# A change to a kernel

A Trainium2 kernel in raw Bass. Each change is traced through the code before it is run; then its result is given, and at the end why.

## The inputs

From the reference program:

~~~python
D_MODEL = 1024
BATCH = 1
SEQ = 256
DEPTH = 2
N_GROUPS = 4
GROUP_HEADS = 4
GROUP_WIDTH = D_MODEL // N_GROUPS
HEAD_DIM = GROUP_WIDTH // GROUP_HEADS
MIX_WIDTH = N_GROUPS * GROUP_WIDTH
CONV_WIDTH = 3
RWKV_DECAY_RANK = 64
RWKV_ICLR_RANK = 64
RWKV_GATE_RANK = 128
RWKV_GN_EPS = 64e-5
RET_CHUNK = 128
MLA_Q_RANK = 384
MLA_KV_RANK = 128
MLA_NOPE = 64
MLA_ROPE = 32
MLA_V = 64
ATTN_BLOCK = 128
D_FF = 2816
ROPE_BASE = 10000.0
NORM_EPS = 1e-6
MAX_POS_OFFSET = 4096
IN_SPLITS = (
    GROUP_WIDTH, GROUP_WIDTH, GROUP_WIDTH,
    GROUP_WIDTH, GROUP_WIDTH, GROUP_WIDTH,
    RWKV_DECAY_RANK, RWKV_DECAY_RANK,
    RWKV_ICLR_RANK, RWKV_ICLR_RANK,
    RWKV_GATE_RANK,
    GROUP_WIDTH, GROUP_WIDTH, GROUP_WIDTH, GROUP_WIDTH,
    MLA_Q_RANK, MLA_KV_RANK + MLA_ROPE,
)
IN_WIDTH = sum(IN_SPLITS)
N_MIXERS = 2
N_POOL_LAYERS = (DEPTH + 1) // 2
N_DN_LAYERS = DEPTH // 2
RMS_EPS = 1e-6
POOL_WINDOWS = (2, 4, 8, 16)
POOL_GROUPS = len(POOL_WINDOWS)
DN_CONV = 4
def setup_inputs(seed=0):
    out = dict(first_inputs(seed))
    for name, value in second_inputs(seed + 1).items():
        if name != "x":
            out[name + "_2"] = value
    return out
def setup_inputs(seed=0):
    import zlib
    import numpy as np
    out = dict(_drawn_inputs(seed))
    spreads = {}
    factors = {'rwkv_w2_f': 22.199,
     'rwkv_w2_b': 8.0,
     'rwkv_a2_b': 2.682,
     'rwkv_k_k': 87.629,
     'rwkv_lnx_b': 5.166,
     'ret_gn_g': 3.316,
     'mla_q_a_norm': 8.0,
     'mla_kv_a_norm': 4.969,
     'moe_router_b_2': 5.485,
     'rwkv_k_a': 2.718,
     'rwkv_lnx_g': 2.687}
    for name, (base, spread) in spreads.items():
        noise = np.random.default_rng([zlib.crc32(name.encode()), seed]).standard_normal(out[name].shape)
        drawn = base * np.exp(spread * noise) if base else spread * noise
        out[name] = __import__('jax').numpy.asarray(drawn.astype(out[name].dtype))
    for name, factor in factors.items():
        out[name] = (out[name] * factor).astype(out[name].dtype)
    return out
~~~

## The kernel

This version passes the check below. Parts that the changes do not touch are left out, as marked.

~~~python
from contextlib import ExitStack
import numpy as np
import concourse.bass as bass
from concourse import mybir
F32 = mybir.dt.float32
F32R = mybir.dt.float32r
BF16 = mybir.dt.bfloat16
I32 = mybir.dt.int32
U32 = mybir.dt.uint32
ALU = mybir.AluOpType
ACT = mybir.ActivationFunctionType
AX = mybir.AxisListType
P = 128
D = 1024
C = D // P
S = 256
TT = S // P
DEPTH = 2
# ... lines 19 to 21 left out
FG = FF // GW
EG = EF // GW
E = 8
IN_W = 3488
# ... lines 26 to 32 stand in the diff
              ("rwkv_w0_b", 2), ("rwkv_a0_f", 2), ("rwkv_a0_b", 2), ("rwkv_k_k", 2), ("rwkv_k_a", 2),
              ("rwkv_r_k", 2), ("rwkv_lnx_g", 2), ("rwkv_lnx_b", 2), ("ret_gn_g", 2),
              ("mla_q_a_norm", 3), ("mla_kv_a_norm", 1)]
LV = {}
# ... lines 37 to 40 left out
NLV = _at
SECOND_VECS = [("final_norm", 8), ("norm_mix_g_2", 16), ("norm_ffn_g_2", 16), ("dn_norm_g_2", 1), ("dn_conv_w_2", 96)]
SV = {}
_at = 0
for _name, _n in SECOND_VECS:
    SV[_name] = _at
    _at += _n
NSV = _at
CONST = {}
_cw = 0
for _name, _n in [("ident", 128), ("small", 16), ("ones", 128), ("bdones", 128), ("stack", 64), ("low64", 6 * 64), ("up64", 6 * 64), ("strict_low64", 64), ("strict_up64", 64),
# ... lines 52 to 56 left out
SMALL = {"eps": 0, "gn_eps": 1, "half_pi": 2, "nope": 3, "zero": 4, "one": 5}
def constants():
# ... lines 59 to 64 left out
    put("ident", np.eye(P))
# ... lines 66 to 102 left out
    sm[:, SMALL["one"]] = 1.0
    put("small", sm)
    return c
def vectors(inputs):
    rows = [np.asarray(inputs[name])[l].reshape(n, P) for l in range(DEPTH) for name, n in LAYER_VECS]
# ... lines 108 to 114 left out
def pool_bands():
    t = np.arange(S)
    bands = np.zeros((P, 4, BAND_W), np.float32)
    for g, width in enumerate((2, 4, 8, 16)):
# ... lines 119 to 123 left out
FLAGS = ["arrived", "consts", "x_in", "vecs", "x_part", "sq_part", "mean", "root", "y_part", "scaled", "transposed", "norm_hi", "row_made", "row_taken",
         "xt_ready", "pos_in", "angles", "decay_in", "grow_in", "x_out"]
# ... lines 126 to 130 left out
               "rk_eMK", "rk_X", "rk_Xsb", "rk_wu", "rk_wsb", "rk_usb", "rk_h", "rk_gp", "rk_gsb", "rk_s",
               "rk_ssb", "rk_prodd", "rk_bonus", "rk_y", "rk_dev", "rk_sqd", "rk_yn", "rk_yT"]
SOLVE_FLAGS = ["sol_T0", "sol_T1", "sol_TT0", "sol_TT1", "sol_y0", "sol_y1", "sol_ysb0", "sol_ysb1", "sol_z0", "sol_z1"]
SECOND_FLAGS = ["pooled", "pool_u0", "pool_u", "pool_m", "pool_hi", "pool_w", "pool_r", "x_final", "narrow_in", "narrow_hi", "narrow_lo", "narrow_sum", "narrow_row", "narrow_done", "dn_z0", "dn_z", "dn_sp", "dn_tap", "dn_gc", "dn_eg",
# ... lines 135 to 141 stand in the diff
APART = ("rwkv", "dn_in", "dn_core")
SECOND_PLAN = ['pool', 'ffn3', 'dn_in', 'dn_core', 'dn_out', 'route', 'moe', 'final2']
def build(nc, a, out):
    with ExitStack() as ctx:
# ... lines 146 to 151 left out
        vec = sb("vec", [P, DEPTH * NLV + NSV])
        raw = sb("raw", [P, RAW, TILE])
        whi = sb("whi", [P, SPLIT, TILE], F32R)
        wlo = sb("wlo", [P, SPLIT, TILE], F32R)
        xboth = sb("xboth", [P, C, 2, S], F32R)
        xhi, xlo = xboth[:, :, 0, :], xboth[:, :, 1, :]
        hhi = sb("hhi", [P, 2, 2, S], F32R)
        hlo = sb("hlo", [P, 2, 2, S], F32R)
        work = sb("work", [P, WORK])
        U = sb("U", [P, 32, S])
        rope = sb("rope", [P, 4, S])
# ... lines 163 to 165 left out
        tiny = sb("tiny", [P, 128])
        dn_tiny = sb("dn_tiny", [P, 288])
        dn_rows = sb("dn_rows", [P, 16])
        nar = sb("nar", [P, C * 16])
# ... lines 170 to 172 left out
        idx_u = sb("idx_u", [P, TT, E], U32)
        zero = sb("zero", [P, HALF], BF16)
        ps = ctx.enter_context(nc.psum_tensor("ps", [P, 8, HALF], F32))
        def const(name, lo=0, n=None, p=P):
            s, w = CONST[name]
            return con[0:p, s + lo:s + lo + (w if n is None else n)]
        def small(name, p=P):
            return const("small", SMALL[name], 1, p)
# ... lines 181 to 186 left out
        far_landed = [sem(f"far_landed{i}") for i in range(FAR)]
        far_free = [sem(f"far_free{i}") for i in range(FAR)]
# ... lines 189 to 211 left out
        def take(eng, s, n=1):
            eng.wait_ge(s, n)
            eng.sem_clear(s)
# ... lines 215 to 217 left out
        def section_end_pool(pool):
            pool.wait_ge(f["arrived"], 3)
            pool.sem_clear(flag_range)
            for k in go.values():
                pool.sem_inc(k, 1)
        def raw_slot(n):
            return raw[:, n % RAW, :], raw_landed[n % RAW], raw_free[n % RAW]
        def load_tile(sp, n, src, slot_of=raw_slot):
            buf, landed, free_ = slot_of(n)
            take(sp, free_)
            sp.dma_start(buf[:, 0:src.shape[1] * src.shape[2]]
                         .rearrange("p (c f) -> p c f", c=src.shape[1]), src).then_inc(landed, 16)
        def load_apart(sp, n, src):
            take(sp, raw_free[n % RAW])
            dst = raw[:, n % RAW, :].rearrange("p (c a f) -> p c a f", c=C, a=2)
            for i in range(2):
                sp.dma_start(dst[:, :, i, :], src[:, :, 3 * i * P:(3 * i + 1) * P]).then_inc(raw_landed[n % RAW], 16)
        def cols(w, row0, col0, width=GW, blocks=C):
            return w[bass.ds(row0, blocks * P), bass.ds(col0, width)].rearrange("(c p) f -> p c f", p=P)
        def split_hi(act, n, width=TILE, landed=16, slot_of=raw_slot):
            buf, here, _ = slot_of(n)
            act.wait_ge(here, landed)
            act.sem_clear(here)
            act.copy(whi[:, n % SPLIT, 0:width], buf[:, 0:width]).then_inc(hi_ready[n % RAW], 1)
        def split_lo(dve, n, width=TILE, slot_of=raw_slot):
            buf, _, free_ = slot_of(n)
            dve.tensor_tensor(wlo[:, n % SPLIT, 0:width], buf[:, 0:width], whi[:, n % SPLIT, 0:width],
                              ALU.subtract).then_inc(split_ready[n % SPLIT], 1)
# ... lines 246 to 261 left out
        PARTS = [(t, s) for t in range(TT) for s in range(2)]
        def x_half(t, s):
            return x[:, t, s * HALF:(s + 1) * HALF]
        def squares_scalar(act, scratch=work[:, WORK - HALF:WORK]):
            act.activation(tiny[:, 72:73], small("one"), ACT.Sqrt)
            for i, (t, s) in enumerate(PARTS):
                act.wait_ge(f["x_part"], i + 1)
                if i == len(PARTS) - 1:
                    act.sem_clear(f["x_part"])
                act.activation(scratch, x_half(t, s), ACT.Square, scale=1.0 / 32,
                               accum_out=tiny[:, i:i + 1])
                act.drain().then_inc(f["sq_part"], 1)
                if i >= 2:
                    act.wait_ge(f["mean"], i - 1)
                    if i == len(PARTS) - 1:
                        act.sem_clear(f["mean"])
                    act.activation(tiny[:, 2 + i + 6:2 + i + 7], tiny[:, 2 + i:2 + i + 1], ACT.Sqrt).then_inc(f["root"], 1)
        def norm_scalar(act, gain, first, scratch=work[:, WORK - HALF:WORK]):
            squares_scalar(act, scratch)
            for c in range(C):
                act.wait_ge(f["transposed"], c + 1)
                if c == C - 1:
                    act.sem_clear(f["transposed"])
                act.activation(xhi[:, c, :], turned_x(c, first), ACT.Copy, scale=gain(c)).then_inc(f["norm_hi"], 1)
        def mean_vector(dve, t):
            dve.wait_ge(f["sq_part"], 2 * t + 2)
            if t == TT - 1:
                dve.sem_clear(f["sq_part"])
            dve.tensor_scalar(tiny[:, 4 + t:5 + t], tiny[:, 2 * t:2 * t + 1], tiny[:, 2 * t + 1:2 * t + 2], EPS,
                              ALU.add, ALU.add).then_inc(f["mean"], 1)
        def rstd_vector(dve, t):
            if t == TT - 1:
                mean_vector(dve, t)
            dve.wait_ge(f["root"], t + 1)
            if t == TT - 1:
                dve.sem_clear(f["root"])
            dve.reciprocal(tiny[:, 6 + t:7 + t], tiny[:, 10 + t:11 + t])
            dve.drain()
        def scale_vector(dve):
            for t in range(TT):
                rstd_vector(dve, t)
                dve.tensor_scalar(turn[:, t, :], const("ident"), tiny[:, 6 + t:7 + t], None,
                                  ALU.mult).then_inc(f["scaled"], 1)
        def norm_vector(dve, gain, first):
            scale_vector(dve)
            for c in range(C):
                dve.wait_ge(f["norm_hi"], c + 1)
                if c == C - 1:
                    dve.sem_clear(f["norm_hi"])
                dve.scalar_tensor_tensor(out=xlo[:, c, :], in0=turned_x(c, first), scalar=gain(c), in1=xhi[:, c, :],
                                         op0=ALU.mult, op1=ALU.subtract).then_inc(f["xt_ready"], 1)
        BY_HALF = [(t, s) for s in range(2) for t in range(TT)]
        def squares_of(act, order, i, flag="x_part"):
            t, s = order[i]
            act.wait_ge(f[flag], i + 1)
            act.activation(work[:, WORK - HALF:WORK], x_half(t, s), ACT.Square, scale=1.0 / 32,
                           accum_out=tiny[:, 2 * t + s:2 * t + s + 1])
            act.drain().then_inc(f["sq_part"], 1)
        def means_vector(dve):
            take(dve, f["sq_part"], len(PARTS))
            dve.tensor_tensor(tiny[:, 4:4 + TT], tiny[:, 0:2 * TT:2], tiny[:, 1:2 * TT:2], ALU.add).then_inc(f["mean"], 1)
        def roots_of(act):
            take(act, f["mean"])
            act.activation(tiny[:, 10:10 + TT], tiny[:, 4:4 + TT], ACT.Sqrt, bias=small("eps")).then_inc(f["root"], 1)
        def enter_scalar(act, gain, order=PARTS, splits=None):
# ... lines 327 to 331 left out
            for s in range(2):
                act.wait_ge(f["transposed"], s + 1)
                if s == 1:
                    act.sem_clear(f["transposed"])
                for c in range(4 * s, 4 * s + 4):
                    act.activation(xhi[:, c, :], turned_x(c, FFN_BANK), ACT.Copy, scale=gain(c)).then_inc(f["norm_hi"], 1)
# ... lines 338 to 345 left out
        def enter_vector(dve, gain, splits=None):
            for c in range(C):
# ... lines 348 to 350 left out
                if c == C - 1:
                    dve.sem_clear(f["norm_hi"])
                dve.scalar_tensor_tensor(out=xlo[:, c, :], in0=turned_x(c, FFN_BANK), scalar=gain(c), in1=xhi[:, c, :],
                                         op0=ALU.mult, op1=ALU.subtract).then_inc(f["xt_ready"], 1)
# ... lines 355 to 360 left out
        def factor_vector(dve, scale):
            for t in range(TT):
                dve.tensor_scalar(turn[:, t, :], const("ident"), tiny[:, 6 + t:7 + t], None, ALU.mult)
            dve.tensor_scalar(tiny[:, 12:12 + TT], tiny[:, 6:6 + TT], scale, None, ALU.mult)
            dve.drain().then_inc(f["scaled"], 1)
        def enter_tensor(pe, order=PARTS):
            def turn_block(t, c):
                return pe.transpose(turned_x(c, FFN_BANK)[:, t * P:(t + 1) * P], x[:, t, c * P:(c + 1) * P], const("ident"))
            def turn_blocks(*blocks):
                for t, c in blocks:
                    tr = turn_block(t, c)
                return tr
            first, second = [(0, c) for c in range(4)], [(1, c) for c in range(4)]
            pe.wait_ge(f["x_part"], 1)
            turn_blocks(*first)
            pe.wait_ge(f["x_part"], 2)
            if order is PARTS:
                turn_blocks((0, 4), (0, 5))
                pe.wait_ge(f["x_part"], 3)
                turn_blocks(*second).then_inc(f["transposed"], 1)
                pe.wait_ge(f["x_part"], 4)
                rest = [(0, 6), (0, 7)]
            else:
                turn_blocks(*second).then_inc(f["transposed"], 1)
                pe.wait_ge(f["x_part"], 3)
                turn_blocks((0, 4), (0, 5), (0, 6))
                pe.wait_ge(f["x_part"], 4)
                rest = [(0, 7)]
            turn_blocks(*rest, *((1, c) for c in range(4, 8))).then_inc(f["transposed"], 1)
        def row_tensor(pe):
            take(pe, f["scaled"])
            pe.sem_clear(f["x_part"])
# ... lines 393 to 402 left out
        def norm_tensor(pe, first):
            for t in range(TT):
                pe.wait_ge(f["scaled"], t + 1)
                if t == TT - 1:
                    pe.sem_clear(f["scaled"])
                for c in range(C):
                    mm = pe.matmul(turned_x(c, first)[:, t * P:(t + 1) * P], x[:, t, c * P:(c + 1) * P], turn[:, t, :],
                                   start=True, stop=True)
                    if t == TT - 1:
                        mm.then_inc(f["transposed"], 1)
        def wait_xt(pe, c):
            pe.wait_ge(f["xt_ready"], c + 1)
            if c == C - 1:
                pe.sem_clear(f["xt_ready"])
        FFN_BANK = 4
# ... lines 418 to 420 left out
        def refill_scalar(act, n):
            take(act, tile_done[(n - 1) % SPLIT])
            split_hi(act, n - 1 + SPLIT)
# ... lines 424 to 504 left out
        def ffn_scalar(act, n, groups):
            def gate(m, q):
                take(act, tile_done[m % SPLIT])
                act.copy(two(sil[:, q, :]), two_parts(GATE_BANK)[1]).then_inc(gate_copied, 1)
                split_hi(act, m + SPLIT)
                take(act, gate_summed)
                act.activation(sil[:, q, :], sil[:, q, :], ACT.Silu)
# ... lines 512 to 561 left out
        def add_y(dve, scale, after_first=lambda: None, mean_ahead=False):
# ... lines 563 to 594 left out
                    dve.sem_inc(f["x_part"], 1)
# ... lines 596 to 619 left out
        def second_vec(name, first=0):
            at = DEPTH * NLV + SV[name] + first
            return lambda c: vec[:, at + c:at + c + 1]
# ... lines 623 to 684 left out
        def project_scalar(act, n, total, dst, width=lambda j: TILE, ahead=lambda j: None):
# ... lines 686 to 691 left out
        def project_vector(dve, n, total, dst, rows=lambda j: slice(0, P), width=lambda j: TILE, ahead=lambda j: None):
# ... lines 693 to 698 left out
        def add_out(part, name, row0=lambda l: l * D, early=lambda act: None, mean_ahead=False, begin=lambda dve: None):
            tiles = C // 2
            def stream(sp, n, l):
                for j in range(tiles):
                    load_tile(sp, n + j, cols(w[name], row0(l) + 2 * j * P, 0, D, 2))
                return n + tiles
            def tensor(pe, n, l):
                for j in range(tiles):
                    down(pe, n + j, tuple([h[:, 2 * j + b, :] for b in range(2)] for h in (xhi, xlo)), TT,
                         j == tiles - 1, fresh=(j == 0))
                return n + tiles
            def scalar(act, n, l):
                early(act)
                for j in range(tiles - 1):
                    refill_scalar(act, n + j + 1)
                return n + tiles
            def vector(dve, n, l):
                begin(dve)
                for j in range(tiles - 1):
                    refill_vector(dve, n + j + 1)
                add_y(dve, 1.0, mean_ahead=mean_ahead)
                return n + tiles
            STREAM[part], TENSOR[part], VECTOR[part], SCALAR[part] = stream, tensor, vector, scalar
# ... lines 722 to 735 left out
        QD = 96
# ... lines 737 to 749 left out
        def halves_of(bank, n=2, r=slice(0, P)):
            return ps[r, bank:bank + n, :].rearrange("p k (b t) -> p (k b) t", b=2)
        def half_of(bank, i, r=slice(0, P)):
# ... lines 753 to 845 left out
        def mla_turn_tensor(pe):
            for h in range(4):
# ... lines 848 to 850 left out
                for k in range(TT):
                    for t in range(TT):
                        tr = pe.transpose(ps[:, 3 + h, k * S + t * P:k * S + (t + 1) * P],
# ... lines 854 to 892 left out
        def mix_in_scalar(act, n, l):
# ... lines 894 to 898 left out
            for p, j in enumerate(IN_ORDER):
# ... lines 900 to 916 left out
                elif p == 9:
                    act.wait_ge(f["mla_max"], 1)
                    for h in range(4):
                        for t in range(TT):
                            i = 2 * h + t
                            e = act.activation(probs[:, h, t, :], half_of(3 + h, t), ACT.Exp, bias=tiny[:, 16 + i:17 + i],
                                               scale=QD ** -0.5, accum_out=tiny[:, 24 + i:25 + i])
# ... lines 924 to 944 left out
        def mla_norm_vector(dve):
# ... lines 946 to 948 left out
            for c in range(4):
                gain = layer_vec("mla_q_a_norm")(c) if c < 3 else layer_vec("mla_kv_a_norm")(0)
                st = dve.scalar_tensor_tensor(out=U[:, U_QA + c, :], in0=U[:, U_QA + c, :], scalar=gain,
# ... lines 952 to 1074 left out
        def four(bank):
            return ps[:, bank, :].rearrange("p (c m) -> p c m", c=4)
# ... lines 1077 to 1126 left out
        U_flat = U.rearrange("p b t -> p (b t)")
# ... lines 1128 to 1161 left out
        MASKS = (("low64", "up64", "strict_up64", "incl_up64"), ("up64", "low64", "strict_low64", "incl_low64"))
# ... lines 1163 to 1179 left out
        def rk_scalar(act, n, l):
# ... lines 1181 to 1220 left out
            act.activation(tiny[:, 56:64], tiny[:, 48:56], ACT.Sqrt, bias=small("gn_eps"),
                           scale=1.0 / 64).then_inc(f["rk_std"], 1)
# ... lines 1223 to 1421 left out
        def rk_evacuate_vector(dve, d):
            lo, up, strict, incl = MASKS[d]
# ... lines 1424 to 1435 left out
        def rk_state_vector(dve, d, k):
            c = RANK[d][k]
            dve.wait_ge(f["rk_s"], 2 * (k - 1) + d + 1)
            for b in range(2):
                st = dve.scalar_tensor_tensor(out=rk_S[d][:, k - 1, b, :], in0=ps[:, H_BANK[d], (2 * (k - 1) + b) * 64:(2 * (k - 1) + b + 1) * 64],
# ... lines 1441 to 1456 left out
        def rk_vector(dve, n, l):
# ... lines 1458 to 1477 left out
            for b in range(2):
                st = dve.scalar_tensor_tensor(out=by_pair(rk_prod)[:, b, :], in0=U[:, U_R + b, :],
# ... lines 1480 to 1614 left out
            pe.sem_clear(f["x_part"])
# ... lines 1616 to 1627 left out
        def pool_scalar(act, n, l):
            def hi(g):
# ... lines 1630 to 1640 left out
            for p in range(POOL_TILES):
                m = n + p
                take(act, tile_done[m % SPLIT])
                act.activation(pool_u[:, p % 2, 0, :], ps[:, pool_bank(p, 0), 0:GW], ACT.Copy,
                               scale=pool_r[:, 0:1]).then_inc(f["pool_u0"], 1)
# ... lines 1646 to 1653 left out
        def pool_vector(dve, n, l):
            def lo(g):
                hi, lo_ = pool_parts(g)
# ... lines 1657 to 1663 left out
                dve.tensor_tensor(x_half(t, s), ps[:, 2 * t + s, :], x_half(t, s), ALU.add).then_inc(f["x_part"], 1)
# ... lines 1665 to 1699 left out
        NH = 8
# ... lines 1701 to 1725 left out
        dn_sq, dn_on = dn_W, th_in(work[:, 0:2048])
        dn_out = work[:, 2048:4096].rearrange("p (h t) -> p h t", h=NH)
# ... lines 1728 to 1731 left out
        def per_token(col, t, lo=0, n=NH, m=P):
# ... lines 1733 to 1741 left out
        def dn_norm_small_scalar(act, src, cols_n):
            act.wait_ge(f["narrow_in"], 16)
            act.copy(nar_hi[:, 0:C * cols_n], nar[:, 0:C * cols_n]).then_inc(f["narrow_hi"], 1)
        def narrow_vector(dve, cols_n):
            dve.wait_ge(f["narrow_hi"], 1)
            dve.tensor_tensor(nar_lo[:, 0:C * cols_n], nar[:, 0:C * cols_n], nar_hi[:, 0:C * cols_n],
                              ALU.subtract).then_inc(f["narrow_lo"], 1)
        def narrow_tensor(pe, cols_n):
            pe.wait_ge(f["narrow_lo"], 1)
            for c in range(C):
                for k, (wn, part) in enumerate(((nar_hi, 0), (nar_lo, 0), (nar_hi, 1))):
                    mm = pe.matmul(ps[0:cols_n, 7, 0:S], wn[:, c * cols_n:(c + 1) * cols_n], (xhi, xlo)[part][:, c, :],
                                   start=(c == 0 and k == 0), stop=(c == C - 1 and k == 2))
            mm.then_inc(f["narrow_sum"], 1)
        def narrow_row_vector(dve, cols_n):
            dve.wait_ge(f["narrow_sum"], 1)
            dve.tensor_copy(nar_row[0:cols_n, :], ps[0:cols_n, 7, 0:S]).then_inc(f["narrow_row"], 1)
        def narrow_turn_tensor(pe, cols_n):
            pe.wait_ge(f["narrow_row"], 1)
            for t in range(TT):
                tr = pe.transpose(ps[:, 6, t * cols_n:(t + 1) * cols_n], nar_row[0:cols_n, t * P:(t + 1) * P],
                                  const("ident", p=cols_n, n=cols_n))
            tr.then_inc(f["narrow_done"], 1)
# ... lines 1765 to 1827 left out
        def dn_in_scalar(act, n, l):
# ... lines 1829 to 1841 left out
            for j in range(DN_TILES):
# ... lines 1843 to 1877 left out
                for b in range(2):
                    if j < DN_CONV:
                        tap = act.activation(dn_pre[j % 2][:, b, :], dn_bank(m, b), ACT.Copy,
                                             scale=second_vec("dn_conv_w_2")(72 + 2 * j + b))
# ... lines 1882 to 1888 left out
        def dn_in_vector(dve, n, l):
# ... lines 1890 to 1893 left out
            for j in range(DN_TILES):
                if j == 1:
                    narrow_row_vector(dve, 16)
                elif j == 4:
                    dve.wait_ge(f["vecs"], 32)
# ... lines 1899 to 1908 left out
                elif j == 10:
                    dve.wait_ge(f["dn_eg"], 1)
                    dve.tensor_tensor(dn_tail, ps[:, 6, 16:32].rearrange("p (t h) -> p t h", t=TT), dn_gc,
                                      ALU.subtract).then_inc(f["dn_tail"], 1)
# ... lines 1913 to 1947 left out
                if j < DN_CONV:
                    dve.wait_ge(f["dn_tap"], j + 1)
                    for k in (2, 1, 0):
                        for b in range(2):
                            st = 3 - k
                            dst = dn_pre[j % 2][:, b, st:S]
# ... lines 1954 to 1961 left out
        def dn_turn_tensor(pe, round_, src, t):
            if round_:
                pe.wait_ge(f["dn_taken"], round_)
            for h in range(NH):
                tr = pe.transpose(ps[:, 6 + h // 4, (h % 4) * P:(h % 4 + 1) * P], U[:, src + h, t * P:(t + 1) * P],
                                  const("ident"))
            tr.then_inc(f["dn_turned"], 1)
        def dn_core_tensor(pe):
# ... lines 1970 to 2011 left out
            def read_out(c, h, bank_):
                t, r = c // 2, HALVES[c % 2]
                dst = ps[:, bank_, h * 64:(h + 1) * 64]
# ... lines 2015 to 2025 left out
            for h in range(NH):
                one, two_ = read_out(1, h, 4)
# ... lines 2028 to 2062 left out
            for t in range(TT):
                pe.wait_ge(f["dn_on"], t + 1)
                for h in range(NH):
                    tr = pe.transpose(ps[:, (6, 0)[t] + h // 4, (h % 4) * P:(h % 4 + 1) * P], dn_on[:, t, h, :],
                                      const("ident"))
                tr.then_inc(f["dn_oT"], 1)
# ... lines 2069 to 2071 left out
        def dn_out_tensor(pe, t, bank):
# ... lines 2073 to 2086 left out
            mm.then_inc(f["dn_o"], 1)
        def dn_core_scalar(act):
            def take_turned(round_, t, *pairs):
                act.wait_ge(f["dn_turned"], round_)
                for h in range(NH):
                    for dst, col in pairs:
                        st = act.activation(dst[:, t, h, :], ps[:, 6 + h // 4, (h % 4) * P:(h % 4 + 1) * P], ACT.Copy,
                                            scale=col[:, t, h:h + 1])
                st.then_inc(f["dn_taken"], 1)
            take_turned(1, 0, (dn_v, dn_vs))
            for t in range(TT):
                act.wait_ge(f["dn_Lt"], t + 1)
                act.copy(dn_LT[t], bank(4 + t)).then_inc(f["dn_LTs"], 1)
# ... lines 2100 to 2104 left out
            for t in range(TT):
                act.wait_ge(f["dn_w"], t + 1)
                act.activation(dn_W[:, t], wide_two((6, 0)[t]), ACT.Copy, scale=-1.0).then_inc(f["dn_ws"], 1)
            for c in (1, 2):
                act.wait_ge(f["dn_a"], c)
                act.copy(dn_A[:, c - 1], wide_two((6, 0)[c - 1])).then_inc(f["dn_as"], 1)
            for t in range(TT):
                act.wait_ge(f["dn_o"], t + 1)
                act.activation(dn_sq[:, t], wide_two((4, 2)[t]), ACT.Square).then_inc(f["dn_sqd"], 1)
            act.wait_ge(f["dn_om"], 2)
            act.activation(dn_ms, dn_tmp, ACT.Sqrt, bias=small("eps"), scale=1.0 / P).then_inc(f["dn_or"], 1)
            for t in range(TT):
                for q in range(2):
                    act.wait_ge(f["dn_om2"], 2 * t + q + 1)
                    act.copy(xhi[:, 4 * q:4 * q + 4, t * P:(t + 1) * P],
                             dn_out[:, 4 * q:4 * q + 4, t * P:(t + 1) * P]).then_inc(f["dn_hi"], 1)
        def dn_core_vector(dve):
# ... lines 2122 to 2158 left out
            for t in range(TT):
                dve.wait_ge(f["dn_sqd"], t + 1)
                dve.tensor_reduce(dn_tmp[:, t], dn_sq[:, t], AX.X, ALU.add)
                d_()
                dve.tensor_tensor(dn_tmp[:, t], dn_tmp[:, t], dn_rqq[:, t], ALU.mult).then_inc(f["dn_om"], 1)
            dve.wait_ge(f["dn_or"], 1)
# ... lines 2165 to 2168 left out
            for t in range(TT):
                dve.tensor_tensor(dn_on[:, t], wide_two((4, 2)[t]), per_token(dn_ms, t), ALU.mult).then_inc(f["dn_on"], 1)
            for t in range(TT):
                dve.wait_ge(f["dn_oT"], t + 1)
                tk = slice(t * P, (t + 1) * P)
                for q in range(2):
                    dve.scalar_tensor_tensor(out=dn_out[:, 4 * q:4 * q + 4, tk], in0=wide_one((6, 0)[t] + q),
                                             scalar=second_vec("dn_norm_g_2")(0),
                                             in1=U[:, DN_Z + 4 * q:DN_Z + 4 * q + 4, tk], op0=ALU.mult,
                                             op1=ALU.mult).then_inc(f["dn_om2"], 1)
            for t in range(TT):
                tk = slice(t * P, (t + 1) * P)
                for q in range(2):
                    dve.wait_ge(f["dn_hi"], 2 * t + q + 1)
                    dve.tensor_tensor(xlo[:, 4 * q:4 * q + 4, tk], dn_out[:, 4 * q:4 * q + 4, tk],
                                      xhi[:, 4 * q:4 * q + 4, tk], ALU.subtract)
        TOP = 2
        OVER = 3
# ... lines 2187 to 2194 stand in the diff
            at = m_at[0]
            m_at[0] += n
            v = work[:, at:at + n]
            return v.rearrange("p (t e) -> p t e", t=TT) if dims else v
# ... lines 2199 to 2202 left out
        logit = mt(16, 1)
# ... lines 2204 to 2208 left out
        sel = mt(16, 1)
# ... lines 2210 to 2217 left out
        hot_o = mt(8 * OVER).rearrange("p (k e) -> p k e", k=OVER)
        mtmp = mt(8)
        bias_r = mt(8)
        ids_f = mt(16)
# ... lines 2222 to 2229 stand in the diff
                s = (m - n) % RING
                if s < RAW:
                    return raw_slot(n + s)
                return far[s - RAW], far_landed[s - RAW], far_free[s - RAW]
            return slot_of
        def open_far(dve):
# ... lines 2236 to 2246 stand in the diff
            pe.matmul(ps[:, 0, 8:16], const("ones"), sel[:, 0, :], start=False, stop=True)
            pe.matmul(ps[:, 1, 0:8], const("ones"), sel[:, 0, :], start=True, stop=False)
            pe.matmul(ps[:, 1, 0:8], const("ones"), sel[:, 1, :], start=False, stop=True).then_inc(f["ranks"], 1)
            return n
        def route_loads(act):
            act.dma_start(nar[:, 0:C * E].rearrange("p (c f) -> p c f", c=C),
# ... lines 2253 to 2288 stand in the diff
            d_()
            for t in range(TT):
                dve.max_index(idx_u[:, t, :], tops[:, t, :], logit[:, t, :])
            dve.tensor_tensor(wts[:, :, 1:2], tops[:, :, 1:2], tops[:, :, 0:1], ALU.subtract)
            d_().then_inc(f["top"], 1)
            dve.tensor_copy(idx_f, idx_u[:, :, :])
            d_()
            for t in range(TT):
                io = const("iota", 0, E)
# ... lines 2298 to 2300 left out
            dve.tensor_tensor(sel, hot1, hot2, ALU.add).then_inc(f["sel"], 1)
            dve.wait_ge(f["top_exp"], 1)
# ... lines 2303 to 2313 left out
            dve.wait_ge(f["ranks"], 1)
            dve.scalar_tensor_tensor(out=hot1, in0=ps[:, 0, 0:16].rearrange("p (t e) -> p t e", t=TT), scalar=1.0,
                                     in1=sel, op0=ALU.add, op1=ALU.mult)
            dve.tensor_scalar(over, ps[:, 1, 0:8], float(P), None, ALU.is_gt)
            d_()
            dve.tensor_scalar(slot_t[:, :, 0:E], hot1, -1.0, None, ALU.add)
# ... lines 2320 to 2322 left out
            d_().then_inc(f["picked"], 1)
# ... lines 2324 to 2348 left out
        def xhalf(q):
            return slice(q * P, (q + 1) * P)
# ... lines 2351 to 2390 left out
        def moe_tensor(pe, n, l):
# ... lines 2392 to 2397 left out
            def lower(m):
                if m not in first_tiles:
                    take_split(pe, m)
                    pe.sem_clear(hi_ready[m % RAW])
            def by_token(m, dst, q, part_ready=lambda k: None):
                for k in range(2):
                    part_ready(k)
                    upper(m + k)
                    for c in range(C // 2):
                        for part in (xhi, xlo):
                            pe.matmul(dst, part[:, k * C // 2 + c, xhalf(q)], whi[:, (m + k) % SPLIT, c * EW:(c + 1) * EW],
                                      start=(k == 0 and c == 0 and part is xhi), stop=False)
                    lower(m + k)
                    for c in range(C // 2):
                        mm = pe.matmul(dst, xhi[:, k * C // 2 + c, xhalf(q)], wlo[:, (m + k) % SPLIT, c * EW:(c + 1) * EW],
                                       start=False, stop=(k == 1 and c == C // 2 - 1))
                    mm.then_inc(tile_done[(m + k) % SPLIT], 1)
            def gate(m, g, q):
                by_token(m, ps[:, 4, :], q)
            def up(m, g, q):
                by_token(m, ps[:, 6, :], q)
            def turn():
                take(pe, hid_made)
                for b in range(4):
                    tr = pe.transpose(ps[:, 2, b * P:(b + 1) * P], hid[:, b * P:(b + 1) * P], const("ident"))
                tr.then_inc(hid_turned, 1)
# ... lines 2424 to 2445 left out
            def turn_pick(bank):
                take(pe, f["picked"])
                for t in range(TT):
                    tr = pe.transpose(ps[:, bank, t * P:(t + 1) * P], gpick[:, t, :], const("ident"))
                tr.then_inc(f["pick_turned"], 1)
            def gather(bank, b):
                for c in range(4 * b, 4 * b + 4):
                    for t in range(TT):
                        mm = pe.matmul(ps[:, bank, (c % 4) * P:(c % 4 + 1) * P], moe_x[:, t, c * P:(c + 1) * P],
                                       pick[:, t, :], start=(t == 0), stop=(t == TT - 1))
                return mm
            def item(m, q, last=False):
                for g in range(1, EN):
                    G = q * EN + g
                    gate(m, G, q)
# ... lines 2461 to 2475 left out
                    elif g == 4 and not last:
                        gather(7, 0).then_inc(f["gathered"], 1)
                    elif g == 5 and not last:
                        take(pe, f["bank_read"])
                        gather(3, 1).then_inc(f["gathered"], 1)
                    m += 6
                return m
            def between(m, q):
                G = (q + 1) * EN
                take(pe, f["xt_ready"])
                gate(m, G, 1 - q)
                turn()
# ... lines 2488 to 2498 stand in the diff
            with long_loop(pe, pairs):
                for q in range(2):
                    between(item(n + q * ITEM_TILES, q), q)
            between(item(n, 0), 0)
# ... lines 2503 to 2511 left out
        def moe_scalar(act, n, l):
# ... lines 2513 to 2520 left out
                act.activation(sil[:, g % 2, :], ps[:, 4, :], ACT.Silu)
                split_hi(act, m + 1 + SPLIT, slot_of=slot_of)
            def turned(g):
# ... lines 2524 to 2530 stand in the diff
            def item(m, q, end, last=False):
                for g in range(1, EN):
                    G = q * EN + g
                    gated(m, G, end)
                    if g == 4:
                        take(act, f["pick_turned"])
                        act.copy(gpick_t, ps[:, 5, 0:2 * P])
                    turned(G - 1)
                    if g == 5 and not last:
                        take(act, f["gathered"])
                        gather_hi(7, 0, 1 - q).then_inc(f["gather_hi"], 1)
                    elif g == 6 and not last:
                        take(act, f["gathered"])
                        gather_hi(3, 1, 1 - q).then_inc(f["gather_hi"], 1)
# ... lines 2545 to 2548 left out
            def between(m, q, end):
                G = (q + 1) * EN
                gated(m, G, end)
                turned(G - 1)
# ... lines 2553 to 2562 stand in the diff
            next_split(n + 3, open_end)
            n += 4
            pairs = act.value_load(ids[0:1, 12:13], min_val=E // 2 - 1, max_val=SLOTS // 2 - 1)
            with long_loop(act, pairs):
# ... lines 2567 to 2574 left out
        def moe_vector(dve, n, l):
# ... lines 2576 to 2582 left out
            def turned(g):
                take(dve, hid_hi)
                dve.tensor_tensor(hl[:, g % 2], ps[:, 2, :].rearrange("p (k t) -> p k t", t=P), hh[:, g % 2],
                                  ALU.subtract).then_inc(hid_ready[0], 1)
            def make_gpick(i):
                for t in range(TT):
                    dve.tensor_scalar(gpick[:, t, :], const("iota"), slot_t[:, t, bass.ds(i, 1)],
                                      gate_t[:, t, bass.ds(i, 1)], ALU.is_equal, ALU.mult)
            def add_back(bank, t, s):
# ... lines 2592 to 2599 stand in the diff
                    G = q * EN + g
                    refill(m, end)
                    if g == 2:
                        take(dve, f["back"])
# ... lines 2604 to 2611 left out
                    elif g == 5 and not last:
                        take(dve, f["gather_hi"])
                        gather_lo(7, 0, 1 - q)
                    elif g == 6 and not last:
                        take(dve, f["gather_hi"])
                        gather_lo(3, 1, 1 - q).then_inc(f["xt_ready"], 1)
# ... lines 2618 to 2620 left out
                    if g == 1:
# ... lines 2622 to 2624 left out
                        dve.drain().then_inc(f["picked"], 1)
# ... lines 2626 to 2638 left out
                refill(m + 3, end)
                make_hid(G)
                refill(m + 4, end)
                refill(m + 5, end)
# ... lines 2643 to 2652 stand in the diff
            make_hid(0)
            n += 4
            pairs = dve.value_load(ids[0:1, 12:13], min_val=E // 2 - 1, max_val=SLOTS // 2 - 1)
            with long_loop(dve, pairs) as j:
# ... lines 2657 to 2663 left out
            for t in range(TT):
                for s in range(2):
                    if (t, s) == PARTS[-1]:
                        mean_vector(dve, 0)
                    add_back(4 + 2 * t + s, t, s).then_inc(f["x_part"], 1)
# ... lines 2669 to 2671 left out
        w = {k: flat2(a[k]) for k in ("ffn1_w_gate", "ffn1_w_up", "ffn1_w_down", "ffn2_w_gate", "ffn2_w_up",
                                      "ffn2_w_down", "w_in", "w_out", "ffn_w_gate_2", "ffn_w_up_2",
                                      "ffn_w_down_2", "pool_w_in_2", "dn_w_in_2", "dn_w_out_2")}
        STREAM, TENSOR, VECTOR, SCALAR, POOL = {}, {}, {}, {}, {}
        def add_ffn(part, gain, names, scale, in_layers, order=PARTS, mean_ahead=False):
# ... lines 2677 to 2704 left out
        def add_final(part, then):
            grow = final_row
            def scalar(act, n, l):
                squares_scalar(act, moe_scratch)
# ... lines 2709 to 2711 left out
            def vector(dve, n, l):
                for t in range(TT):
                    rstd_vector(dve, t)
                take(dve, f["grow_in"], 16)
                for t in range(TT):
                    for s in range(2):
                        if then == "x_part" and (t, s) == PARTS[-1]:
                            mean_vector(dve, 0)
                        dve.scalar_tensor_tensor(out=x_half(t, s), in0=x_half(t, s), scalar=tiny[:, 6 + t:7 + t],
# ... lines 2721 to 2736 left out
                return go_on
            STREAM[part] = lambda sp, n, l: n
            TENSOR[part], VECTOR[part], SCALAR[part], POOL[part] = wrap(tensor), wrap(vector), wrap(scalar), wrap(pool)
        STREAM["pool"], TENSOR["pool"], VECTOR["pool"], SCALAR["pool"] = pool_stream, pool_tensor, pool_vector, pool_scalar
# ... lines 2741 to 2747 stand in the diff
        block = ctx.enter_context(nc.Block())
        @block.sync
        def _(sp):
            start_sync(sp)
            n = 0
            for l in range(DEPTH):
# ... lines 2754 to 2762 left out
        def run(eng, name, table, start):
            start(eng)
            n = 0
            for l in range(DEPTH):
# ... lines 2767 to 2821 left out
~~~

## The check

Each version is built for the chip and then run in the instruction-level simulator with its race detector on. The run must end, and the outputs must be finite and agree with the reference within bounds. A version can fail by a data race, a semaphore race, a deadlock, NaN or inf, wrong values, a read of memory that it has not written, or a refusal by the build. The simulator fills memory that was never written with NaN and refuses most reads of bytes that still belong to an earlier tile.

## Change 1, to the kernel above

~~~diff
--- before.py
+++ after.py
@@ -26,7 +26,7 @@
 TILE = C * GW
 RAW = 6
 SPLIT = 3
-FAR = 6
+FAR = 4
 EPS = 1e-6
 HALF = 512
 LAYER_VECS = [("ffn1_norm", 8), ("mix_norm", 8), ("ffn2_norm", 8), ("conv_w", 6), ("rwkv_w0_f", 2),
@@ -135,7 +135,7 @@
                 "dn_tail", "dn_conv", "dn_silu", "dn_sq", "dn_ss", "dn_rt", "dn_gr", "dn_unit", "dn_turned",
                 "dn_taken", "dn_diag", "dn_spread", "dn_gram", "dn_L", "dn_Lt", "dn_LTs", "dn_qks", "dn_qkt", "dn_qkTs",
                 "dn_dec", "dn_exp", "dn_w", "dn_u", "dn_ws", "dn_us", "dn_a", "dn_as", "dn_r", "dn_rs", "dn_s",
-                "dn_o", "dn_sqd", "dn_on", "dn_oT", "dn_om", "dn_om2", "dn_or", "dn_hi", "sel", "ranks", "top", "top_exp", "picked", "pick_turned", "gathered", "gather_hi",
+                "dn_o", "dn_sqd", "dn_on", "dn_oT", "dn_om", "dn_om2", "dn_or", "dn_hi", "sel", "ranks", "top", "top_exp", "picked", "pick_turned", "gathered", "gather_hi", "turned_act", "moe_x",
                 "bank_read", "y_made", "y_taken", "back"]
 WORK = 10368
 LAYER_PLAN = ['ffn1', 'mix_in', 'rwkv', 'out', 'ffn2']
@@ -2187,8 +2187,7 @@
         ITEMS = E + OVER
         SLOTS = ITEMS + ITEMS % 2
         moe_x = xs
-        moe_row = rope.rearrange("p a b -> p (a b)")
-        ye = moe_row
+        ye = rope.rearrange("p a b -> p (a b)")
         moe_scratch = sil[:, 0, :]
         m0 = 3584
         def mt(n, *dims):
@@ -2222,8 +2221,11 @@
         final_row = mt(D)
         FAR_AT = WORK - 2 * TILE
         assert m_at[0] <= FAR_AT
-        far = ([U_flat[:, i * TILE:(i + 1) * TILE] for i in range(4)]
-               + [work[:, FAR_AT + i * TILE:FAR_AT + (i + 1) * TILE] for i in range(2)])
+        turned_tok = work[:, FAR_AT:FAR_AT + TILE].rearrange("p (c t) -> p c t", c=C)
+        nar_gain = nar[:, C * E:2 * C * E]
+        moe_gain = second_vec("norm_ffn_g_2", C)
+        moe_gains = vec[:, DEPTH * NLV + SV["norm_ffn_g_2"] + C:DEPTH * NLV + SV["norm_ffn_g_2"] + 2 * C]
+        far = [U_flat[:, i * TILE:(i + 1) * TILE] for i in range(FAR)]
         RING = RAW + FAR
         def moe_slots(n):
             def slot_of(m):
@@ -2236,11 +2238,22 @@
             for i in range(FAR):
                 dve.sem_inc(far_free[i], 1)
         def route_tensor(pe, n, l):
-            norm_tensor(pe, FFN_BANK)
-            for c in range(C):
-                wait_xt(pe, c)
-            narrow_tensor(pe, 8)
-            narrow_turn_tensor(pe, 8)
+            for i, (t, s) in enumerate(PARTS):
+                pe.wait_ge(f["x_part"], i + 1)
+                for c in range(4 * s, 4 * s + 4):
+                    tr = pe.transpose(ps[:, 4 + c // 2, (c % 2) * S + t * P:(c % 2) * S + (t + 1) * P],
+                                      x[:, t, c * P:(c + 1) * P], const("ident"))
+                tr.then_inc(f["transposed"], 1)
+            for t in range(TT):
+                if t == 0:
+                    take(pe, f["turned_act"], 2)
+                    pe.wait_ge(f["narrow_lo"], 1)
+                else:
+                    take(pe, f["xt_ready"], 2)
+                for c in range(C):
+                    mm = pe.matmul(ps[:, 2, t * E:(t + 1) * E], turned_tok[:, c, t * P:(t + 1) * P],
+                                   nar_gain[:, c * E:(c + 1) * E], start=(c == 0), stop=(c == C - 1))
+                mm.then_inc(f["narrow_done"], 1)
             pe.wait_ge(f["sel"], 1)
             pe.matmul(ps[:, 0, 0:8], const("tri"), sel[:, 0, :], start=True, stop=True)
             pe.matmul(ps[:, 0, 8:16], const("tri"), sel[:, 1, :], start=True, stop=False)
@@ -2253,36 +2266,62 @@
                           flat2(a["moe_router_w_2"]).rearrange("(c p) f -> p c f", p=P)).then_inc(f["narrow_in"], 16)
             act.dma_start(bias_r, a["moe_router_b_2"].rearrange("o e -> (o e)").partition_broadcast(P)) \
                .then_inc(f["vecs"], 16)
-            act.dma_start(moe_row, a["norm_ffn_g_2"][1, :].partition_broadcast(P)).then_inc(f["vecs"], 16)
+        def turned_part(i):
+            t, s = PARTS[i]
+            src = ps[:, 4 + 2 * s:6 + 2 * s, :].rearrange("p b (c t) -> p b c t", c=2)[:, :, :, t * P:(t + 1) * P]
+            dst = turned_tok[:, 4 * s:4 * s + 4, t * P:(t + 1) * P].rearrange("p (b c) t -> p b c t", b=2)
+            return dst, src
         def route_scalar(act, n, l):
-            norm_scalar(act, second_vec("norm_ffn_g_2", C), FFN_BANK, moe_scratch)
+            act.activation(tiny[:, 72:73], small("one"), ACT.Sqrt)
+            for i, (t, s) in enumerate(PARTS):
+                act.wait_ge(f["x_part"], i + 1)
+                act.activation(moe_scratch, x_half(t, s), ACT.Square, scale=1.0 / 32, accum_out=tiny[:, i:i + 1])
+                act.drain().then_inc(f["sq_part"], 1)
+                if i < 2:
+                    act.wait_ge(f["transposed"], i + 1)
+                    act.copy(*turned_part(i)).then_inc(f["turned_act"], 1)
+            for t in range(TT):
+                act.wait_ge(f["mean"], t + 1)
+                act.activation(tiny[:, 10 + t:11 + t], tiny[:, 4 + t:5 + t], ACT.Sqrt).then_inc(f["root"], 1)
+            act.sem_clear(f["mean"])
+            for t in range(TT):
+                act.wait_ge(f["scaled"], t + 1)
+                act.activation(moe_x[:, t, :], x[:, t, :], ACT.Copy, scale=tiny[:, 6 + t:7 + t]).then_inc(f["moe_x"], 1)
+            act.sem_clear(f["scaled"])
             act.dma_start(final_row, a["final_norm_g_2"].partition_broadcast(P)).then_inc(f["grow_in"], 16)
-            dn_norm_small_scalar(act, None, E)
-            refill_scalar(act, n)
             act.wait_ge(f["top"], 1)
             act.activation(wts[:, :, 0:1], wts[:, :, 1:2], ACT.Exp).then_inc(f["top_exp"], 1)
+            refill_scalar(act, n)
             return n
         def make_pick(dve, dst, i):
             for t in range(TT):
                 dve.tensor_scalar(dst[:, t, :], const("iota"), slot_t[:, t, bass.ds(i, 1)], None, ALU.is_equal)
         def route_vector(dve, n, l):
             d_ = dve.drain
-            norm_vector(dve, second_vec("norm_ffn_g_2", C), FFN_BANK)
-            narrow_vector(dve, E)
-            dve.wait_ge(f["vecs"], 32)
-            for t in range(TT):
-                dve.scalar_tensor_tensor(out=moe_x[:, t, :], in0=x[:, t, :], scalar=tiny[:, 6 + t:7 + t], in1=moe_row,
-                                         op0=ALU.mult, op1=ALU.mult)
-            narrow_row_vector(dve, E)
+            dve.wait_ge(f["narrow_in"], 16)
+            dve.tensor_tensor(nar_gain.rearrange("p (c e) -> p c e", c=C), nar[:, 0:C * E].rearrange("p (c e) -> p c e", c=C),
+                              moe_gains.unsqueeze(2).to_broadcast([P, C, E]), ALU.mult).then_inc(f["narrow_lo"], 1)
+            dve.wait_ge(f["transposed"], 3)
+            dve.tensor_copy(*turned_part(2)).then_inc(f["xt_ready"], 1)
+            mean_vector(dve, 0)
+            dve.wait_ge(f["transposed"], 4)
+            dve.tensor_copy(*turned_part(3)).then_inc(f["xt_ready"], 1)
+            for t in range(TT):
+                rstd_vector(dve, t)
+                dve.sem_inc(f["scaled"], 1)
+            dve.sem_clear(f["transposed"])
+            dve.sem_clear(f["x_part"])
             dve.memset(slot_t[:, :, ITEMS:SLOTS], -1.0)
             dve.memset(gate_t[:, :, ITEMS:SLOTS], 0.0)
             dve.memset(ids_f, 0.0)
             dve.tensor_copy(spare5[:, 32:40], const("iota", 0, E))
             d_()
             dve.tensor_copy(ids_f[:, 0:E], const("iota", 0, E))
-            dve.wait_ge(f["narrow_done"], 1)
-            dve.tensor_tensor(logit, ps[:, 6, 0:16].rearrange("p (t e) -> p t e", t=TT),
-                              bias_r.unsqueeze(1).to_broadcast([P, TT, E]), ALU.add)
+            dve.wait_ge(f["vecs"], 16)
+            for t in range(TT):
+                dve.wait_ge(f["narrow_done"], t + 1)
+                dve.scalar_tensor_tensor(out=logit[:, t, :], in0=ps[:, 2, t * E:(t + 1) * E], scalar=tiny[:, 6 + t:7 + t],
+                                         in1=bias_r, op0=ALU.mult, op1=ALU.add)
             d_()
             for t in range(TT):
                 dve.max(tops[:, t, :], logit[:, t, :])
@@ -2488,11 +2527,14 @@
                 up(m + 2, G, 1 - q)
                 downs(m + 4, G - 1, True)
             take(pe, f["picked"])
+            pe.wait_ge(f["moe_x"], TT)
             for b in range(2):
-                mm = gather(2 + b, b)
-            mm.then_inc(f["gathered"], 1)
-            take(pe, f["xt_ready"])
-            gate(n, 0, 0)
+                gather(2 + b, b).then_inc(f["gathered"], 1)
+            def first_rows(k):
+                pe.wait_ge(f["xt_ready"], k + 1)
+                if k == 1:
+                    pe.sem_clear(f["xt_ready"])
+            by_token(n, ps[:, 4, :], 0, first_rows)
             up(n + 2, 0, 0)
             n += 4
             pairs = pe.value_load(ids[0:1, 12:13], min_val=E // 2 - 1, max_val=SLOTS // 2 - 1)
@@ -2524,7 +2566,9 @@
                 take(act, hid_turned)
                 act.copy(hh[:, g % 2], ps[:, 2, :].rearrange("p (k t) -> p k t", t=P)).then_inc(hid_hi, 1)
             def gather_hi(bank, b, q):
-                return act.copy(xhi[:, 4 * b:4 * b + 4, xhalf(q)], four(bank))
+                for c in range(4 * b, 4 * b + 4):
+                    hi = act.activation(xhi[:, c, xhalf(q)], four(bank)[:, c % 4, :], ACT.Copy, scale=moe_gain(c))
+                return hi
             def y_copy():
                 take(act, f["y_made"])
                 act.copy(ye, ps[:, 0:2, :].rearrange("p a b -> p (a b)")).then_inc(f["y_taken"], 1)
@@ -2553,10 +2597,10 @@
                 for k in range(2, 6):
                     next_split(m + k, end)
                 y_copy()
-            take(act, f["gathered"])
             for b in range(2):
-                hi = gather_hi(2 + b, b, 0)
-            hi.then_inc(f["gather_hi"], 1)
+                act.wait_ge(f["gathered"], b + 1)
+                gather_hi(2 + b, b, 0).then_inc(f["gather_hi"], 1)
+            act.sem_clear(f["gathered"])
             open_end = n + 10 * ITEM_TILES
             gated(n, 0, open_end)
             next_split(n + 2, open_end)
@@ -2592,8 +2636,10 @@
                 xv = x[:, t, s * HALF:(s + 1) * HALF]
                 return dve.tensor_tensor(xv, xv, ps[:, bank, :], ALU.add)
             def gather_lo(bank, b, q):
-                return dve.tensor_tensor(xlo[:, 4 * b:4 * b + 4, xhalf(q)], four(bank), xhi[:, 4 * b:4 * b + 4, xhalf(q)],
-                                         ALU.subtract)
+                for c in range(4 * b, 4 * b + 4):
+                    lo = dve.scalar_tensor_tensor(out=xlo[:, c, xhalf(q)], in0=four(bank)[:, c % 4, :], scalar=moe_gain(c),
+                                                  in1=xhi[:, c, xhalf(q)], op0=ALU.mult, op1=ALU.subtract)
+                return lo
             def item(m, q, i, end, last=False):
                 m += SPLIT
                 for g in range(1, EN):
@@ -2643,10 +2689,10 @@
             dve.memset(ye, 0.0)
             dve.memset(gpick_t, 0.0)
             dve.drain().then_inc(f["y_taken"], 1)
-            take(dve, f["gather_hi"])
             for b in range(2):
-                lo = gather_lo(2 + b, b, 0)
-            lo.then_inc(f["xt_ready"], 1)
+                dve.wait_ge(f["gather_hi"], b + 1)
+                gather_lo(2 + b, b, 0).then_inc(f["xt_ready"], 1)
+            dve.sem_clear(f["gather_hi"])
             open_end = n + 10 * ITEM_TILES
             for k in range(4):
                 refill(n + SPLIT + k, open_end)
@@ -2741,7 +2787,7 @@
         STREAM["dn_in"], TENSOR["dn_in"], VECTOR["dn_in"], SCALAR["dn_in"] = (dn_in_stream, dn_in_tensor, dn_in_vector,
                                                                               dn_in_scalar)
         add_mix("dn_core", dn_core_tensor, dn_core_vector, dn_core_scalar)
-        add_out("dn_out", "dn_w_out_2", lambda l: 0, route_loads, True, open_far)
+        add_out("dn_out", "dn_w_out_2", lambda l: 0, route_loads, False, open_far)
         STREAM["route"] = lambda sp, n, l: n
         TENSOR["route"], VECTOR["route"], SCALAR["route"] = route_tensor, route_vector, route_scalar
         STREAM["moe"], TENSOR["moe"], VECTOR["moe"], SCALAR["moe"] = moe_stream, moe_tensor, moe_vector, moe_scalar
~~~

### Trace

1. The diff, in order:
   - `FAR` goes 6→4, so the far buffers and `far_landed`/`far_free` drop to four.
   - Flags `turned_act` and `moe_x` are added.
   - `moe_row` goes away and `ye` keeps the rope bytes.
   - `turned_tok` takes `work[6272:8320]`. `nar_gain` takes `nar[64:128]`. `far` holds only U tiles, so `RING` is 10.
   - `route_tensor` transposes x into banks 4-7 and puts the router product in bank 2.
   - `route_loads` drops one DMA.
   - `route_scalar` and `route_vector` are rewritten.
   - The moe prologue is split into two gather halves. `gather_hi` and `gather_lo` apply the gain.
   - `add_out` passes `mean_ahead=False`.

2. New bytes. `FAR_AT` = 10368 − 4096 = 6272, and `turned_tok` ends at 8320. `assert m_at[0] <= FAR_AT` keeps the moe temporaries below it. The earlier version let weight DMAs enter this range after `open_far`, at the start of dn_out, so it is already dead during route. `nar` is 128 wide; `nar_gain` uses 64:128 and the router DMA writes 0:64. DVE waits `narrow_in` 16, writes `nar_gain`, increments `narrow_lo`, and PE waits for that before its first router matmul. No unwritten byte is read.

3. Are the norm counts complete? ACT increments `sq_part` four times. DVE `mean_vector(dve, 0)` waits 2. `rstd_vector(0)` waits `root` 1. `rstd_vector(1)` calls `mean_vector(1)`, which waits 4 and clears, then `root` 2. ACT waits `mean` 1 and 2, then clears. With `mean_ahead=False` only the route code makes mean 0, so it is made once. `scaled` rises to 2 after drains; ACT waits 1 and 2 before its clear. These counts close.

4. `transposed` rises to 4. ACT waits 1 and 2, DVE 3 and 4. DVE clears after `root` 2, which follows ACT's waits. `x_part` is cleared at the same place; PE's wait for 4 came before `transposed` 4, ACT's before `sq_part` 4. `turned_act` 2 guards token tile 0, and `xt_ready` 2 guards tile 1. `vecs` now gets one DMA, and its wait is 16. All closed.

5. Is PSUM shared in time? PE part 0 writes banks 4,5 columns t=0 and ACT copies them after `transposed` 1. PE part 2 writes banks 4,5 columns t=1 after only `x_part` 3. No line orders it behind ACT's copy. The bytes are disjoint but the bank and quadrants are the same, which the Trainium skill (PSUM page) calls a collision on hardware. In the old route, `norm_tensor` released `transposed` per chunk, and that version passed. That is not a proof of safety, so the suspicion stays open as possible.

6. Bank 2 for logits: `add_y` reads bank 2 before `x_part` 4, and PE has waited for 4. DVE reads columns 0:8 while PE may write 8:16, the same kind of disjoint sharing as in step 5.

7. Gather prologue. PE waits `moe_x` 2, and `gathered` goes to 1, then 2. ACT waits 1 and 2 and clears; DVE does the same on `gather_hi`; PE `first_rows` waits 1 and 2 on `xt_ready` and clears. The gain is `second_vec("norm_ffn_g_2", C)`, the same rows as before, now applied after the gather. Since each pick selects one token, the product is equal.

8. Ring arithmetic. `slot_of` is `(m - n) % RING` with a fixed n. `long_loop` repeats one traced body, `for q in range(2): between(item(n + q * ITEM_TILES, q), q)`, so every trip names the same slots. Continuity across the back edge needs 2·`ITEM_TILES` ≡ 0 mod `RING`. Each group takes six tiles (`m += 6`), so 2·`ITEM_TILES` = 12·`EN`. The old `RING` of 12 divides this for any `EN`. The new value 10 divides it only if `EN` is a multiple of 5.

9. What is `EN`? Its definition is left out. `item` runs `range(1, EN)`, and the branch `g == 6` issues the `xt_ready` that `between` takes, so `EN` ≥ 7. That branch as the final trip fits `EN` = 7: `ITEM_TILES` 42, pair 84, 84 % 10 = 4. `EN` = 10 would stay consistent, but nothing printed points to it.

10. Does the consumers' phase matter? ACT reaches its loop having split tiles 0 to 6 (`gated(n, ...)` splits n+4, `next_split(n + 3)` splits n+6). Its body covers tiles 7 to 90, so the slots run 7,8,9,0,…,9,0. Tile 90 sits in slot 0, and the next trip starts at slot 7 again. DVE has the same phase: `refill(n + SPLIT + k)` for k = 0..3.

11. The SP stream body is left out. The natural form loads whole items, phase 0: slots 0..9 repeated and ending at tile 83 in slot 3, then slot 0 on the next trip. Tile 84: ACT waits the landed flag of slot 4, while SP fills 0,1,2,3,4,…. ACT consumes slots 4,5,6,7,8,9 for tiles 84-89 (wrong tiles) and slot 0 for tile 90. It then waits on slot 7.

12. SP by then has slots 1,2,3 loaded and never taken, and slot 0 freed once. It refills slot 0 and blocks on `take(sp, free_)` of slot 1. Slot 1 is freed only after ACT and DVE split it, and both wait for slot 7, which SP would load six tiles later. No engine can move. `pairs` has `min_val` E//2−1 = 3, so the back edge is always crossed.

13. Could an earlier fault come first? Each slot still has its landed/free handshake, so the misordered tiles give wrong numbers, not an unordered access, and the run never reaches the output comparison. Only a stream phase of exactly 7, or an `EN` divisible by 5, would avoid this.

14. Weighing. Route rewrite, gains and flags close. The shared PSUM banks of step 5 are a possible conflict. The ring of 10 against an 84-tile body is a stall on every schedule, given the likely `EN` and stream phase. The forecast is a hang in the moe loop, with uncertainty from the omitted `EN` and stream lines.

Verdict before the run: it deadlocks (chance of passing: 35 in 100).

### Result

The version failed with a data race.

~~~text
PsumBankConflict: PSUM bank conflict (core 0): PE WRITE(ps) and the earlier Activation READ(ps) both use PSUM bank 4, partitions 0-31, and nothing orders them: the earlier instruction is Activation instruction #851 and engine PE is only synchronized with Activation instructions through #848.
Prior Instruction I-17079 : ACT TensorCopy wait:S[transposed]>=1 out=[dt.float32@work_set+6272:[[10368, 128], [256, 4], [1, 128]]] in=[dt.float32@ps_set+2048:[[4096, 128], [256, 4], [1, 128]]]  update:S[stage66]++1
Current Instruction I-9578 :  PE Matmult wait:S[x_part]>=3 out=[dt.float32@ps_set+2176:[[4096, 128], [1, 128]]] in=[dt.float32@con_set:[[2354, 128], [1, 128]], dt.float32@x_set+1024:[[2048, 128], [1, 128]]] start_tensor_calc=True stop_tensor_calc=True is_transpose=True tile_size=(128, 128) tile_position=(0, 0) 
~~~

## Trying a fix

Step 5 left this fault open. ACT #851 is the `turned_part(0)` copy, still reading bank 4 at `transposed` 1, while PE's part 2 writes that bank after only `x_part` 3. Parts 1 and 3 repeat it in banks 6 and 7. Step 6's bank 2 reads are the same slip. Step 8's ring of 10 is mended too, as a likely second fault.

~~~diff
--- before.py
+++ after.py
@@ -27,5 +27,5 @@
 RAW = 6
 SPLIT = 3
-FAR = 4
+FAR = 6
 EPS = 1e-6
 HALF = 512
@@ -2226,5 +2226,6 @@
         moe_gain = second_vec("norm_ffn_g_2", C)
         moe_gains = vec[:, DEPTH * NLV + SV["norm_ffn_g_2"] + C:DEPTH * NLV + SV["norm_ffn_g_2"] + 2 * C]
-        far = [U_flat[:, i * TILE:(i + 1) * TILE] for i in range(FAR)]
+        far = ([U_flat[:, i * TILE:(i + 1) * TILE] for i in range(4)]
+               + [work[:, FAR_AT + i * TILE:FAR_AT + (i + 1) * TILE] for i in range(2)])
         RING = RAW + FAR
         def moe_slots(n):
@@ -2237,8 +2238,11 @@
         def open_far(dve):
             for i in range(FAR):
-                dve.sem_inc(far_free[i], 1)
+                if i != 4:
+                    dve.sem_inc(far_free[i], 1)
         def route_tensor(pe, n, l):
             for i, (t, s) in enumerate(PARTS):
                 pe.wait_ge(f["x_part"], i + 1)
+                if i >= 2:
+                    pe.wait_ge(f["turned_act"], i - 1)
                 for c in range(4 * s, 4 * s + 4):
                     tr = pe.transpose(ps[:, 4 + c // 2, (c % 2) * S + t * P:(c % 2) * S + (t + 1) * P],
@@ -2319,6 +2323,7 @@
             dve.tensor_copy(ids_f[:, 0:E], const("iota", 0, E))
             dve.wait_ge(f["vecs"], 16)
-            for t in range(TT):
-                dve.wait_ge(f["narrow_done"], t + 1)
+            dve.wait_ge(f["narrow_done"], TT)
+            dve.sem_inc(far_free[4], 1)
+            for t in range(TT):
                 dve.scalar_tensor_tensor(out=logit[:, t, :], in0=ps[:, 2, t * E:(t + 1) * E], scalar=tiny[:, 6 + t:7 + t],
                                          in1=bias_r, op0=ALU.mult, op1=ALU.add)
~~~

PE now waits for ACT's copy before it reuses each bank pair, and DVE reads bank 2 only after both products. ACT's two copies need only `transposed` 1 and 2, so no wait cycle arises. The ring is 12 again. Slot 4 shares bytes with `turned_tok` and opens only after PE's last read, so the weight load cannot overwrite it. The left-out stream and unseen users of these flags remain the main risk; a pass is more likely than not. Chance of passing: 72 in 100.

The patched version passed the check.

The simulator passed the patched version, which was not run on a chip. The waits on `turned_act` cure the reported conflict. The wait for `TT` gives up reading the first logits during PE's second product; a bank for each token tile would keep that overlap. No run tested it alone, nor the ring of 12, which takes back the change's smaller `FAR` and rests on a guess at the left-out `EN` and stream lines.

## Why change 1 failed

The deciding rule is in the Trainium skill's PSUM page: two engines' accesses to one bank and 32-partition quadrant must be ordered, even on disjoint columns. What protected these lines before is in part left out: `norm_tensor` waited for `scaled`, and ACT's reads for `transposed`, but the layout of `turned_x` is not printed.

On a chip. The harm comes whenever the two accesses overlap. The PSUM page measured a TensorE write against a ScalarE read as an error, with wrong data for the reader, disjoint columns included.

The trace in hindsight. Step 5 found the exact pair, then demoted it because the old `norm_tensor` "passed". `turned_x` is left out, so its layout was assumed. The printed waits sufficed: no PE wait between parts 0 and 2 follows from ACT's copy.

Step 6 saw a second case, called it the same kind as step 5, and step 14 did not weigh it separately. DVE reads `ps[:, 2, 0:8]` after `narrow_done` 1, while PE's t = 1 matmuls need only `xt_ready` 2, raised earlier. That is unordered in bank 2 too; no run showed it by itself.

Steps 8 to 12 built the hang on a guessed `EN` = 7 and an unprinted stream body. Step 14 named that uncertainty, yet let the stall outweigh the conflict of step 5, which rests on printed lines. The patched version has a ring of 12, so its pass does not settle whether a ring of 10 hangs.

Step 13 asked about an earlier fault but looked only at ring handshakes. Route precedes moe, so step 5's pair is met first.

To carry over. When a change lets another engine read part of a PSUM bank before PE has written the rest of the same 32-partition quadrants, check that PE's next write there waits for the read, that the read waits for PE's last write there, or that the parts lie in different banks or quadrants. The same holds for any two engines that access one bank and quadrant.
